# A change to a kernel

A Trainium2 kernel in raw Bass for eight cores. Each change is traced through the code before it is run; then its result is given, and at the end why.

## The inputs

From the reference program:

~~~python
D_MODEL = 1024
BATCH = 4
SEQ = 8192
DEPTH = 4
N_A = DEPTH // 2
N_B = DEPTH - N_A
EXPAND = 2
A_WIDTH = EXPAND * D_MODEL
POOL_WINDOWS = (2, 4, 8, 16)
N_POOL_GROUPS = len(POOL_WINDOWS)
GROUP_WIDTH = A_WIDTH // N_POOL_GROUPS
HEAD_DIM = 64
N_HEADS = D_MODEL // HEAD_DIM
N_KV_HEADS = max(1, N_HEADS // 8)
GQA_GROUPS = N_HEADS // N_KV_HEADS
B_WIDTH = N_HEADS * HEAD_DIM
WINDOW = 128
BLOCK = 128
N_BUCKETS = 32
MAX_DISTANCE = 128
EPS = 1e-6
NEG_INF = -1e30
def setup_inputs(seed: int = 0) -> dict:
    key = jax.random.key(seed)
    ks = jax.random.split(key, 18)
    D, E, GW = D_MODEL, A_WIDTH, GROUP_WIDTH
    nrm = jax.random.normal
    f32 = jnp.float32
    return {
        "x": nrm(ks[0], (BATCH, SEQ, D), f32),
        "c": nrm(ks[1], (BATCH, D), f32),
        "norm_g": 1.0 + 0.05 * nrm(ks[2], (DEPTH, D), f32),
        "ada_w": 0.5 * D ** -0.5 * nrm(ks[3], (DEPTH, D, 3 * D), f32),
        "ada_b": 0.02 * nrm(ks[4], (DEPTH, 3 * D), f32),
        "a_w_in": D ** -0.5 * nrm(ks[5], (N_A, D, 2 * E), f32),
        "a_w_group": GW ** -0.5 * nrm(ks[6], (N_A, N_POOL_GROUPS, GW, GW), f32),
        "a_scale": 1.0 + 0.1 * nrm(ks[7], (N_A, E), f32),
        "a_w_out": E ** -0.5 * nrm(ks[8], (N_A, E, D), f32),
        "kv_norm_g": 1.0 + 0.05 * nrm(ks[9], (D,), f32),
        "kv_ada_w": 0.5 * D ** -0.5 * nrm(ks[10], (D, 2 * D), f32),
        "kv_ada_b": 0.02 * nrm(ks[11], (2 * D,), f32),
        "w_kv": D ** -0.5 * nrm(ks[12], (D, 2 * N_KV_HEADS * HEAD_DIM), f32),
        "b_w_in": D ** -0.5 * nrm(ks[13], (N_B, D, 2 * B_WIDTH), f32),
        "b_sinks": 0.5 * nrm(ks[14], (N_B, N_HEADS), f32),
        "b_w_out": B_WIDTH ** -0.5 * nrm(ks[15], (N_B, B_WIDTH, D), f32),
        "rel_bias": 0.5 * nrm(ks[16], (N_BUCKETS, N_HEADS), f32),
        "final_g": 1.0 + 0.05 * nrm(ks[17], (D,), f32),
    }
~~~

## The kernel

This version passes the check below. Parts that the changes do not touch are left out, as marked.

~~~python
import contextlib
import math
import numpy as np
import concourse.bass as bass
import concourse.mybir as mybir
from concourse.bass_utils import run_bass_kernel_spmd
F32 = mybir.dt.float32
BF16 = mybir.dt.bfloat16
AF = mybir.ActivationFunctionType
ALU = mybir.AluOpType
D = 1024
SEQ = 8192
NB = 4
NCORES = 8
TOK = 4096
HALO = 160
NTOK = TOK + HALO
EPS = 1e-6
NEG = -30000.0
TA = 476
NA = 9
A_T0 = [t * TA for t in range(NA)]
A_T = [min(TA, NTOK - t * TA) for t in range(NA)]
GORD = (3, 2, 1, 0)
SLOT = {3: 0, 2: 1, 1: 2, 0: 3}
WO_K = tuple(g * 4 + j for g in GORD for j in range(4))
A_ST = [(l, t) for l in range(2) for t in range(NA)]
TB = 512
# ... lines 29 to 31 left out
JOBS = {}
# ... lines 33 to 38 left out
JOB_ORDER = [JOBS[(l, t, gi)] for l, t in A_ST for gi in range(4) if (l, t, gi) in JOBS]
AD_ORDER = [("ad", 0, hp) for hp in range(6)] + [j for j in JOB_ORDER if j[0] == "ad"]
# ... lines 41 to 54 left out
def build_nc():
# ... lines 56 to 59 left out
    cT = din("cT", [128, 8])
    vecs = din("vecs", [128, 80])
    adab = din("adab", [128, 112])
    ada = din("ada", [28, 128, 4096])
# ... lines 64 to 66 left out
    wo = din("wo", [2, 2, 128, 8192])
    wkv = din("wkv", [128, 2048])
    bq = din("bq", [2, 128, 8192])
    bz = din("bz", [2, 128, 8192])
    bo = din("bo", [2, 128, 8192])
    sinks = din("sinks", [128, 32])
    ebias = din("ebias", [2, 128, 2048])
    valid = din("valid", [128, 1])
    corr = din("corr", [128, 64])
    y = nc.dram_tensor("y", [128, 8, TOK], F32, kind="ExternalOutput").ap()
    xr = nc.dram_tensor("xr", [2, 128, 8, NTOK], F32, kind="Internal").ap()
    x3 = nc.dram_tensor("x3", [128, 8, TOK], F32, kind="Internal").ap()
    uscr = nc.dram_tensor("uscr", [4, 128, 4096], BF16, kind="Internal").ap()
    MM = {}
    BANK = {}
# ... lines 82 to 85 left out
    def group(key, banks):
        MM[key] = len(MM) + 1
        if banks is None:
            return
        if banks in RINGS:
            r = RINGS[banks]
            rr[banks] += 1
            banks = (r[(rr[banks] - 1) % len(r)],)
        BANK[key] = banks[0]
        BEFORE[key] = [holder[b] for b in banks if b in holder]
        for b in banks:
            holder[b] = key
    def job_groups(job, l):
        if job[0] == "f":
            for kc in range(4):
# ... lines 101 to 116 stand in the diff
                group(("z", l, t, g, j), "a")
            if gi == 1 and nx:
# ... lines 119 to 135 stand in the diff
            group(("s", i, 0, 0), (0, 1))
            group(("s", i, 0, 1), (2, 3))
        if i - 1 >= 8:
            group(("st", "F", i - 1), "p")
        for u in range(8):
            if attn and u < 7:
                group(("s", i, u + 1, 0), (0, 1))
            if 0 <= i + 1 < NI:
                group(("q", i + 1, u), "p")
# ... lines 145 to 176 left out
    RS_F = list(A_FR) + ["halo"]
# ... lines 178 to 183 left out
    RS = tally((f, n) for f in RS_F for n in range(2))
    H_F = [(f, "h") for f in A_FR] + [("halo", "kv")]
# ... lines 186 to 190 left out
    H = tally((f, c) for f in H_F for c in range(8))
# ... lines 192 to 199 left out
    GS = tally([j[1] for j in AD_ORDER if j[2] == 3])
# ... lines 201 to 208 left out
    A_IDX = {s: n for n, s in enumerate(A_ST)}
    with contextlib.ExitStack() as st_:
        def sem(name):
            return st_.enter_context(nc.semaphore(name))
        base = (nc.sbuf_base + 31) // 32 * 32
        assert base + 212800 <= nc.sbuf_usable_end
        def at(name, off, shape, dt):
            return nc.alloc_sbuf_tensor_at(name, [128] + list(shape), dt, offset=base + off)
        W = [at("W%d" % k, 16384 * k, [8192], BF16) for k in range(6)]
# ... lines 218 to 222 left out
        sS = [at("sA", 173344, [2, 16 + TA], F32), at("sB", 177280, [2, 16 + TA], F32)]
        sz = at("sz", 181536, [8, TA], BF16)
        rs = at("rs", 189728, [512], F32)
# ... lines 226 to 235 stand in the diff
        kd = at("kd", 156288, [33, 128], BF16)
        vx = at("vx", 164736, [33, 2, 65], BF16)
        hkv = at("hkv", 173344, [8, 512], BF16)
        pT = at("pT", 181536, [4, 1024], BF16)
        hx = at("hx", 181536, [8, 128], F32)
        kvw = at("kvw", 195872, [2048], BF16)
        E = at("E", 199968, [2, 2, 1024], BF16)
        cT_sb = at("cT_sb", 208160, [8], F32)
        cact = at("cact", 208192, [8], BF16)
        vecs_sb = at("vecs_sb", 208224, [80], F32)
        adab_sb = at("adab_sb", 208544, [112], F32)
        mods = at("mods", 208992, [112], F32)
        gs = at("gs", 209440, [40], F32)
        esink = at("esink", 209600, [2, 2, 2, 4], F32)
        valid_sb = at("valid_sb", 209728, [1], F32)
        corr_sb = at("corr_sb", 209760, [64], F32)
# ... lines 252 to 259 left out
        pb = st_.enter_context(nc.psum_tensor("pb", [128, 8, 512], F32))
        s_mm = sem("s_mm")
        s_acti = sem("s_acti")
        s_sq = sem("s_sq")
        s_rs = sem("s_rs")
        s_h = sem("s_h")
# ... lines 266 to 274 left out
        s_gs = sem("s_gs")
# ... lines 276 to 281 left out
        s_kv = sem("s_kv")
# ... lines 283 to 286 left out
        s_mb = sem("s_mb")
        s_rb = sem("s_rb")
        s_yf = sem("s_yf")
# ... lines 290 to 295 stand in the diff
        s_us = sem("s_us")
        s_kw = sem("s_kw")
        s_est = sem("s_est")
        s_xl = [sem("s_xl%d" % k) for k in range(2)]
        s_xst = [sem("s_xst%d" % k) for k in range(2)]
        s_bl = [sem("s_bl%d" % k) for k in range(3)]
        s_bst = [sem("s_bst%d" % k) for k in range(3)]
        s_hx = sem("s_hx")
        def emptied(key):
# ... lines 305 to 318 left out
            if k in ("k", "v"):
                return s_kv, KV[key]
# ... lines 321 to 325 left out
                return s_rb, CH[r]
            if k == "s":
                return s_ex, EX[r]
# ... lines 329 to 355 stand in the diff
            def take(key):
                for k in BEFORE[key]:
                    s_, n_ = emptied(k)
                    pe.wait_ge(s_, n_)
                return BANK[key]
            def ad(key, src):
                b = take(key)
                for n in range(4):
                    for k in range(8):
                        i_ = pe.matmul(pb[:, b, n:n + 1], lhsT=src[:, k * 512 + n * 128:k * 512 + (n + 1) * 128],
                                       rhs=cact[:, k:k + 1], start=(k == 0), stop=(k == 7))
                i_.then_inc(s_mm, 1)
            def fold(key, wu, wg, kk):
                b = take(key)
                for ic in range(4):
                    i_ = pe.matmul(pb[:, b, :], lhsT=wu[:, ic * 512 + kk * 128:ic * 512 + (kk + 1) * 128],
                                   rhs=wg[:, ic * 512:(ic + 1) * 512], start=(ic == 0), stop=(ic == 3))
                i_.then_inc(s_mm, 1)
            def stats_half(key, f, half, b, T):
                pe.wait_ge(s_sq, SQ[(f, half * 4 + 3)])
                for c in range(4):
# ... lines 377 to 402 stand in the diff
                        pe.wait_ge(s_up[g], 16)
                        pe.wait_ge(s_slot[SLOT[g]], SV[("z", 1, g)])
                    if gi == 0:
                        pe.wait_ge(s_h, H[((("A", l, t), "h"), 7)])
                    for j in range(4):
                        b = take(("u", l, t, g, j))
                        for k in range(8):
                            i_ = pe.matmul(pb[:, b, :T], lhsT=w[:, k * 512 + j * 128:k * 512 + (j + 1) * 128],
                                           rhs=h[:, k, :T], start=(k == 0), stop=(k == 7))
                        i_.then_inc(s_mm, 1)
                    for j in range(4):
                        b = take(("z", l, t, g, j))
                        for k in range(8):
                            i_ = pe.matmul(pb[:, b, :T],
                                           lhsT=w[:, 4096 + k * 512 + j * 128:4096 + k * 512 + (j + 1) * 128],
                                           rhs=h[:, k, :T], start=(k == 0), stop=(k == 7))
                        i_.then_inc(s_mm, 1)
                    if gi == 1 and nx:
                        take(("st",) + nx)
# ... lines 422 to 431 stand in the diff
                        if job[0] == "f":
                            for kc in range(4):
                                fold(("f", 1, job[1], job[2] * 4 + kc), aux[:, 0:2048], aux[:, 2048:4096], kc)
                        else:
                            ad(job, aux[:, 0:4096])
# ... lines 437 to 471 stand in the diff
                    if c % 4 == 0:
                        pe.wait_ge(s_sq, SQ[(f, c + 3)])
                    i_ = pe.matmul(pb[:, b, :], lhsT=ones[:], rhs=(xsq if c < 4 else xsq2)[:, c % 4, :],
                                   start=(c == 0), stop=(c == 7))
                i_.then_inc(s_mm, 1)
            def scores(i, u, kb):
                take(("s", i, u, kb))
                blk, hf = u // 2, u % 2
                key = 4 * (i % 8) + blk + kb
                for g in range(2):
                    i_ = pe.matmul(pb[:, 2 * kb + g, :].rearrange("p (a b) -> p a b", a=4),
# ... lines 483 to 485 left out
                i_.then_inc(s_mm, 1)
            def pv(i, u):
                take(("o", i, u))
                blk = u // 2
                pe.wait_ge(s_pt, EX[(i, u, 1)])
                for g in range(2):
                    for c in range(4):
                        for kb in range(2):
                            i_ = pe.matmul(pb[:, 4 + g, c * 128:c * 128 + 65],
# ... lines 495 to 497 left out
            def turn(i, u):
                b = take(("t", i, u))
                pe.wait_ge(s_o, UN[(i, u)])
                for c in range(4):
                    i_ = pe.transpose(out=pb[:, b, :].bitcast(BF16)[:, c * 128:(c + 1) * 128],
# ... lines 503 to 505 left out
            for i in ITEMS:
# ... lines 507 to 547 left out
                for c in range(8):
                    if 0 <= i + 1 < NI:
# ... lines 550 to 552 left out
                        for k in range(8):
                            i_ = pe.matmul(pb[:, b, :], lhsT=W[1][:, k * 1024 + c * 128:k * 1024 + (c + 1) * 128],
                                           rhs=h[:, k, :], start=(k == 0), stop=(k == 7))
                        i_.then_inc(s_mm, 1)
                    if c == 0 and attn:
                        turn(i, 7)
                if attn:
                    if i % 8 == 0:
                        pe.wait_ge(s_slot[2], SV[("o", layer_of(i))])
                    pe.wait_ge(s_mb, UN[(i, 7)])
                    for c in range(8):
                        b = take(("rb", i, c))
                        for k in range(8):
                            i_ = pe.matmul(pb[:, b, :], lhsT=W[2][:, k * 1024 + c * 128:k * 1024 + (c + 1) * 128],
                                           rhs=mb[:, k, :], start=(k == 0), stop=(k == 7))
                        i_.then_inc(s_mm, 1)
# ... lines 569 to 578 stand in the diff
            def norm(f, key, b, T):
                act.wait_ge(s_mm, MM[key])
                act.activation(out=rs[:, :T], in_=pb[:, b, :T], func=AF.Ln, bias=epsb[:], scale=1.0 / D).then_inc(s_rs, 1)
                act.wait_ge(s_rs, RS[(f, 0)])
                act.activation(out=rs[:, :T], in_=rs[:, :T], func=AF.Exp, scale=-0.5).then_inc(s_rs, 1)
            def shifted(f, c, dst, l, T):
                act.wait_ge(s_tmp, H[(f, c)])
                act.activation(out=dst[:, c, :T], in_=tmp[:, c % 2, :T], func=AF.Identity,
                               bias=mods[:, shift_col(l) + c:shift_col(l) + c + 1]).then_inc(s_h, 1)
            def fold_out(key, dst, kk):
                act.wait_ge(s_mm, MM[key])
                act.activation(out=dst[:, kk * 512:(kk + 1) * 512], in_=pb[:, BANK[key], :],
                               func=AF.Copy).then_inc(s_fo, 1)
            act.wait_ge(s_xl[0], 16)
            squares(("A", 0, 0), 0, xA[0], A_T[0])
            act.wait_ge(s_mm, MM[("sta", 0, 0)])
# ... lines 595 to 600 stand in the diff
            nfold = 0
            for l, t in A_ST:
                T = A_T[t]
                nx = next_stage(l, t)
                n = A_IDX[(l, t)]
# ... lines 606 to 613 stand in the diff
                        act.wait_ge(s_m, M[(l, t, g + 2, 1)])
                    elif n:
                        act.wait_ge(s_m, M[A_ST[n - 1] + (g - 2, 1)])
                    for j in range(4):
                        kk = g * 4 + j
                        act.wait_ge(s_mm, MM[("u", l, t, g, j)])
                        src = pb[:, BANK[("u", l, t, g, j)], :]
                        col = V_AS + l * 16 + kk
                        if t == 0:
                            act.activation(out=v[:, sl + j, 16:16 + HALO], in_=src[:, 0:HALO], func=AF.Identity,
                                           scale=vsc[:, l * 16 + kk:l * 16 + kk + 1])
                            act.activation(out=v[:, sl + j, 16 + HALO:16 + T], in_=src[:, HALO:T], func=AF.Identity,
                                           scale=vecs_sb[:, col:col + 1]).then_inc(s_u, 1)
                        else:
                            act.activation(out=v[:, sl + j, 16:16 + T], in_=src[:, :T], func=AF.Identity,
                                           scale=vecs_sb[:, col:col + 1]).then_inc(s_u, 1)
                    if gi in (1, 2) and nx:
                        if gi == 1:
                            act.wait_ge(s_xl[(n + 1) % 2], 16 * ((n + 1) // 2 + 1))
                        else:
                            act.wait_ge(s_mm, MM[("sta",) + nx])
# ... lines 635 to 641 left out
                    if JOBS.get((l, t, gi), ("",))[0] == "f":
                        _, fg, kh = JOBS[(l, t, gi)]
# ... lines 644 to 646 left out
                        for kc in range(4):
                            fold_out(("f", 1, fg, kh * 4 + kc), aux[:, 4096:6144], kc)
                if nx:
                    if nx[1] == 0:
# ... lines 651 to 660 stand in the diff
            squares("halo", 1, hx, 128)
            norm("halo", ("st", "halo"), 7, 128)
# ... lines 663 to 668 stand in the diff
                    if SQ_F[j] != "halo":
                        act.wait_ge(s_mm, MM[("st",) + (SQ_F[j] if SQ_F[j][0] == "F" else SQ_F[j][1:])])
                act.activation(out=(xsq if c < 4 else xsq2)[:, c % 4, :], in_=xB[i % 3][:, c, :],
                               func=AF.Square).then_inc(s_sq, 1)
            def expo(i, u, kb):
                act.wait_ge(s_mm, MM[("s", i, u, kb)])
                if EX[(i, u, kb)] > 2:
# ... lines 676 to 682 stand in the diff
                    expo(i, 0, 0)
                    expo(i, 0, 1)
                if i - 1 >= 8:
                    if i + 1 < NI:
                        act.wait_ge(s_tmp, H[((("B", i + 1), "h"), 7)])
                    norm(("F", i - 1), ("st", "F", i - 1), BANK[("st", "F", i - 1)], TB)
                for u in range(8):
# ... lines 690 to 696 left out
                    if u in (5, 6) and i + 2 < NI:
                        if u == 5:
                            act.wait_ge(s_bl[(i + 2) % 3], 16 * ((i + 2) // 3 + 1))
                        for c in range((u - 5) * 4, (u - 4) * 4):
                            squares_b(("B", i + 2), c, i + 2)
                if i + 2 < NI:
                    if i - 1 >= 8:
                        act.wait_ge(s_yf, YF[(i - 1, 7)])
                    elif i >= -1:
                        act.wait_ge(s_tmp, H[((("B", i + 1), "h"), 7)])
# ... lines 707 to 712 stand in the diff
                        act.activation(out=szb[:, c, :], in_=pb[:, BANK[("zb", i + 1, c)], :],
                                       func=AF.Silu).then_inc(s_zb, 1)
                    if i + 2 < 8:
# ... lines 716 to 719 left out
                        shifted((("B", i + 2), "kv"), c, hkv, 4, TB)
                if i + 2 < NI:
                    if i + 2 == 0:
                        act.wait_ge(s_ad, AD[("ad", 3, 5)])
# ... lines 724 to 727 left out
                        act.wait_ge(s_rb, CH[(i, c)])
                        squares_b(("F", i), c, i)
            act.wait_ge(s_yf, YF[(NI - 2, 7)])
# ... lines 731 to 737 stand in the diff
                              op0=ALU.mult).then_inc(s_dvi, 1)
            def ad_out(key):
                _, L, hp = key
                c0 = mod_col(L, hp)
                dve.wait_ge(s_mm, MM[key])
                dve.tensor_tensor(out=mods[:, c0:c0 + 4], in0=pb[:, BANK[key], 0:4], in1=adab_sb[:, c0:c0 + 4],
                                  op=ALU.add).then_inc(s_ad, 1)
                if hp == 3:
                    dve.wait_ge(s_ad, AD[key])
                    ng = V_NG + L * 8 if L < 4 else V_KVG
                    sc = L * 24 + 8
                    dve.scalar_tensor_tensor(out=gs[:, L * 8:(L + 1) * 8], in0=mods[:, sc:sc + 8], scalar=1.0,
                                             in1=vecs_sb[:, ng:ng + 8], op0=ALU.add, op1=ALU.mult).then_inc(s_gs, 1)
            tmps = [0]
            def scaled(f, c, x, L, T):
                if tmps[0] >= 2:
                    dve.wait_ge(s_h, tmps[0] - 1)
                tmps[0] += 1
                dve.scalar_tensor_tensor(out=tmp[:, c % 2, :T], in0=x[:, c, :T], scalar=gs[:, L * 8 + c:L * 8 + c + 1],
                                         in1=rs[:, :T], op0=ALU.mult, op1=ALU.mult).then_inc(s_tmp, 1)
            for hp in range(4):
                ad_out(("ad", 0, hp))
            dve.wait_ge(s_gs, GS[0])
# ... lines 761 to 766 stand in the diff
                n = A_IDX[(l, t)]
                x = xA[n % 2]
# ... lines 769 to 774 stand in the diff
                    if t == 0:
                        dve.memset(v[:, sl:sl + 4, 0:16], 0.0).then_inc(s_hal, 1)
                    else:
                        dve.tensor_copy(out=v[:, sl:sl + 4, 0:16], in_=uh[:, g * 4:g * 4 + 4, :]).then_inc(s_hal, 1)
                    for jp in range(2):
# ... lines 780 to 787 left out
                        src = vv
                        lo = 0
                        for k in range(g + 1):
# ... lines 791 to 793 left out
                            dst = sS[k % 2]
                            dve.tensor_tensor(out=dst[:, :, lo + d:16 + T], in0=src[:, :, lo + d:16 + T],
                                              in1=src[:, :, lo:16 + T - d], op=ALU.add).then_inc(s_sum, 1)
                            src = dst
                            lo += d
                        dve.wait_ge(s_sum, SUM[(l, t, g, jp, g)])
                        if t == 0:
                            cols = src[:, :, 16 + HALO:32 + HALO]
                            dve.tensor_tensor(out=cols, in0=cols,
                                              in1=corr_sb[:, g * 16:(g + 1) * 16].unsqueeze(1).to_broadcast([128, 2, 16]),
# ... lines 804 to 806 left out
                        dve.scalar_tensor_tensor(out=yb[:, :, 16:16 + T], in0=src[:, :, 16:16 + T], scalar=1.0 / w,
                                                 in1=vv[:, :, 16:16 + T], op0=ALU.mult, op1=ALU.subtract).then_inc(s_y, 1)
                        dve.wait_ge(s_z, Z[(l, t, g, 2 * jp + 1)])
                        if n and gi == 0 and jp == 0:
                            dve.wait_ge(s_mm, MM[("res",) + A_ST[n - 1] + (7,)])
# ... lines 812 to 820 stand in the diff
                    gc = gate_col(l) + c
                    dve.wait_ge(s_mm, MM[("res", l, t, c)])
                    dve.scalar_tensor_tensor(out=x[:, c, :T], in0=pb[:, BANK[("res", l, t, c)], :T],
                                             scalar=mods[:, gc:gc + 1], in1=x[:, c, :T],
                                             op0=ALU.mult, op1=ALU.add).then_inc(s_res, 1)
                if nx:
# ... lines 827 to 856 stand in the diff
            dve.wait_ge(s_kv, KV[("v", -1)])
            dve.tensor_scalar(out=vx[:, 0, :, :].rearrange("p a b -> p (a b)"),
                              in0=vx[:, 0, :, :].rearrange("p a b -> p (a b)"),
                              scalar1=valid_sb[:, 0:1], scalar2=None, op0=ALU.mult).then_inc(s_vm, 1)
# ... lines 861 to 880 left out
            def gate(i, u):
                blk, hf = u // 2, u % 2
# ... lines 883 to 892 left out
            for i in ITEMS:
# ... lines 894 to 928 left out
                def residual(c):
                    gc = gate_col(layer_of(i)) + c
                    dve.wait_ge(s_mm, MM[("rb", i, c)])
                    dve.scalar_tensor_tensor(out=xB[i % 3][:, c, :], in0=pb[:, BANK[("rb", i, c)], :],
                                             scalar=mods[:, gc:gc + 1], in1=xB[i % 3][:, c, :],
                                             op0=ALU.mult, op1=ALU.add).then_inc(s_rb, 1)
# ... lines 935 to 941 left out
            dve.wait_ge(s_rs, RS[(("F", NI - 1), 1)])
# ... lines 943 to 946 left out
        def _(pool):
            pool.memset(ident[:], 0.0).then_inc(s_pooli, 1)
            pool.wait_ge(s_pooli, 1)
            pool.affine_select(out=ident[:], in_=ident[:], pattern=[[-1, 128]], compare_op=ALU.not_equal, fill=1.0,
# ... lines 951 to 987 stand in the diff
                if job[0] == "f":
                    _, g, kh = job
                    pool.dma_start(out=aux[:, 0:2048], in_=wuT[1, g][:, kh * 2048:(kh + 1) * 2048]).then_inc(s_aux, 16)
                    pool.dma_start(out=aux[:, 2048:4096], in_=wgr[1, g]).then_inc(s_aux, 16)
                else:
                    _, L, hp = job
                    pool.dma_start(out=aux[:, 0:4096], in_=ada[L * 6 + hp]).then_inc(s_aux, 16)
            for n in range(14):
                job_in(n)
            for g in GORD:
# ... lines 998 to 1014 stand in the diff
            pool.dma_start(out=W[1][:], in_=bz[1]).then_inc(s_slot[1], 16)
            pool.wait_ge(s_mm, MM[("rb", 7, 7)])
# ... lines 1017 to 1025 stand in the diff
                src = xT if l == 0 else xr[0]
                if l == 1:
                    k = A_IDX[(0, t)]
                    sp.wait_ge(s_xst[k % 2], 32 * (k // 2 + 1))
                if n >= 2:
                    sp.wait_ge(s_xst[n % 2], 32 * (n // 2))
                    sp.wait_ge(s_xl[n % 2], 16 * (n // 2))
                sp.dma_start(out=xA[n % 2][:, :, :T], in_=src[:, :, A_T0[t]:A_T0[t] + T]).then_inc(s_xl[n % 2], 16)
            def x_out(n):
                l, t = A_ST[n]
                T = A_T[t]
                for half in range(2):
                    sp.wait_ge(s_res, RES[(l, t, half * 4 + 3)])
# ... lines 1039 to 1044 stand in the diff
                for gi, g in enumerate(GORD):
                    if JOBS.get((l, t, gi), ("",))[0] == "f":
                        _, fg, kh = JOBS[(l, t, gi)]
                        nfold += 1
                        sp.wait_ge(s_fo, FO[("f", 1, fg, kh * 4 + 3)])
                        sp.dma_start(out=uscr[fg][:, kh * 2048:(kh + 1) * 2048], in_=aux[:, 4096:6144]).then_inc(s_us, 16)
                    if (l, t) == (0, NA - 1):
                        if gi == 0:
                            sp.wait_ge(s_us, 16 * 8)
                        sp.wait_ge(s_mm, MM[("u", 0, t, g, 3)])
                        sp.dma_start(out=W[SLOT[g]][:, 0:4096], in_=uscr[g]).then_inc(s_up[g], 16)
                if (l, t) == (1, NA - 1):
                    sp.wait_ge(s_xst[0], 32 * 9)
                    sp.dma_start(out=est[:], in_=ebias[0]).then_inc(s_est, 16)
                    sp.wait_ge(s_mm, MM[("z", 1, t, 0, 3)])
                    sp.wait_ge(s_xst[1], 32 * 8)
                    sp.dma_start(out=xB[0][:], in_=xr[1][:, :, HALO:HALO + TB]).then_inc(s_bl[0], 16)
# ... lines 1062 to 1068 left out
            def b_in(i):
                t0 = (i % 8) * TB
# ... lines 1071 to 1132 left out
    vecs = np.concatenate([fm(norm_g[l]) for l in range(4)] + [fm(kv_norm_g), fm(final_g)]
                          + [fm(a_scale[l]) for l in range(2)], axis=1)
    adab = np.concatenate([fm(ada_b[l]) for l in range(4)] + [fm(kv_ada_b)], axis=1)
    sk = f32(b_sinks).reshape(2, 2, 2, 4).transpose(0, 2, 1, 3)
    sinks = np.ascontiguousarray(np.broadcast_to(sk.reshape(1, 32), (128, 32)))
    ada = [pkn(ada_w[l][:, p * 512:(p + 1) * 512], 8) for l in range(4) for p in range(6)]
# ... lines 1139 to 1142 left out
    wo = np.empty((2, 2, 128, 8192), np.float32)
# ... lines 1144 to 1149 left out
        for half in range(2):
# ... lines 1151 to 1162 left out
        b, half = core // 2, core % 2
# ... lines 1164 to 1169 left out
        corr = np.ones((4, 16), np.float32)
# ... lines 1171 to 1188 left out
    res = run_bass_kernel_spmd(nc, in_maps, core_ids=list(range(NCORES)))
    out = np.empty((NB, SEQ, D), np.float32)
    for core in range(NCORES):
        b, half = core // 2, core % 2
# ... lines 1193 to 1195 left out
~~~

## The check

Each version is built for the chip and then run in the instruction-level simulator with its race detector on. The run must end, and the outputs must be finite and agree with the reference within bounds. A version can fail by a data race, a semaphore race, a deadlock, NaN or inf, wrong values, a read of memory that it has not written, or a refusal by the build. The simulator fills memory that was never written with NaN and refuses most reads of bytes that still belong to an earlier tile.

## Change 1, to the kernel above

~~~diff
--- before.py
+++ after.py
@@ -101,16 +101,21 @@
                 group(("f", 1, job[1], job[2] * 4 + kc), "a")
         else:
             group(job, "a")
+    group(("sta", 0, 0), None)
+    group(("st", 0, 0), (7,))
+    for kc in range(8):
+        group(("f", 0, GORD[0], kc), "a")
     for hp in range(4):
         group(("ad", 0, hp), "a")
-    group(("sta", 0, 0), None)
-    group(("st", 0, 0), (7,))
     for l, t in A_ST:
         nx = next_stage(l, t)
         for gi, g in enumerate(GORD):
-            if (l, t) == (0, 0):
+            if (l, t) == (0, 0) and gi:
                 for kc in range(8):
                     group(("f", 0, g, kc), "a")
+            if (l, t) == (0, 0) and gi == 2:
+                group(("ad", 0, 4), "a")
+                group(("ad", 0, 5), "a")
             for j in range(4):
                 group(("u", l, t, g, j), "a")
             for j in range(4):
@@ -119,17 +124,16 @@
                 group(("sta",) + nx, None)
             if gi == 2 and nx:
                 group(("st",) + nx, (7,))
-            if (l, t) == (0, 0) and gi == 1:
-                group(("ad", 0, 4), "a")
-                group(("ad", 0, 5), "a")
             if (l, t, gi) in JOBS:
                 job_groups(JOBS[(l, t, gi)], l)
         for c in range(8):
+            if (l, t) == (1, NA - 1) and c == 4:
+                group(("sta", "halo"), None)
+                group(("st", "halo"), (7,))
+            if (l, t) == (1, NA - 1) and c == 6:
+                group(("k", -1), (7,))
+                group(("v", -1), (7,))
             group(("res", l, t, c), "a")
-    group(("sta", "halo"), None)
-    group(("st", "halo"), (7,))
-    group(("k", -1), "p")
-    group(("v", -1), "p")
     for i in ITEMS:
         attn = i >= 0
         if attn:
@@ -226,10 +230,10 @@
         tmp = at("tmp", 191776, [2, 512], F32)
         aux = at("aux", 195872, [6144], BF16)
         xB = [at("xB%d" % k, 16384 * (3 + k), [8, 512], F32) for k in range(3)]
-        q = at("q", 98304, [2, 8, 512], BF16)
-        szb = at("szb", 114688, [8, 512], BF16)
-        xsq2 = at("xsq2", 122880, [4, 512], BF16)
-        est = at("est", 98304, [2048], F32)
+        q = at("q", 102400, [2, 8, 512], BF16)
+        szb = at("szb", 118784, [8, 512], BF16)
+        xsq2 = at("xsq2", 98304, [4, 512], BF16)
+        est = at("est", 102400, [2048], F32)
         mb = at("mb", 141056, [8, 512], BF16)
         pe_ = at("pe", 149248, [2, 1024], BF16)
         otm = at("otm", 153344, [2, 512], BF16)
@@ -290,6 +294,7 @@
         s_pooli = sem("s_pooli")
         s_vo = sem("s_vo")
         s_init = sem("s_init")
+        s_ct = sem("s_ct")
         s_slot = [sem("s_slot%d" % k) for k in range(6)]
         s_up = [sem("s_up%d" % g) for g in range(4)]
         s_aux = sem("s_aux")
@@ -329,27 +334,26 @@
             if k == "o":
                 return s_o, UN[r]
             return s_mb, UN[r]
-        SV = {}
+        B0 = {0: 0, 1: 0, 2: 32, 3: 64}
+        SV = {"shift": 32, "gate": 64, "scale": 32}
         for g in GORD:
-            b0 = 32 if g == 0 else 0
-            SV[("z", 0, g)] = b0 + 16
-            SV[("z", 1, g)] = b0 + 32
-        SV["scale"] = 32
-        SV[("wo", 0, 0)], SV[("wo", 1, 0)] = 64 + 16, 64 + 32
-        SV["shift"], SV["gate"] = 32, 64
-        SV[("wo", 0, 1)], SV[("wo", 1, 1)] = 64 + 16, 64 + 32
+            for l in range(2):
+                SV[("z", l, g)] = B0[SLOT[g]] + 16 * (l + 1)
+        for l in range(2):
+            for half in range(2):
+                SV[("wo", l, half)] = 32 + 16 * (l + 1)
         for L in (2, 3):
             for n, k in enumerate(("q", "z", "o")):
-                SV[(k, L)] = 32 + 16 * (L - 1)
-        AUXV = {("first", 3): 32, ("first", 1): 64}
+                SV[(k, L)] = B0[n] + 32 + 16 * (L - 1)
+        AUXV = {("first", 3): 32, ("first", 0): 64}
         n_ = 64
         for j in JOB_ORDER:
             n_ += 32 if j[0] == "f" else 16
             AUXV[j] = n_
         def fold_src(g):
-            if g in (3, 1):
+            if g in (3, 0):
                 return aux, s_aux, AUXV[("first", g)]
-            return W[4], s_slot[4], 32 if g == 2 else 64
+            return (W[4], s_slot[4], 32) if g == 2 else (W[5], s_slot[5], 32)
         block = st_.enter_context(nc.Block())
         @block.tensor
         def _(pe):
@@ -377,26 +381,47 @@
                     i_ = pe.matmul(pb[:, b, :T], lhsT=ones[:], rhs=xsq[:, c, :T],
                                    start=(half == 0 and c == 0), stop=(half == 1 and c == 3))
                 i_.then_inc(s_mm, 1)
+            def k_group(i, T):
+                b = take(("k", i))
+                for k in range(8):
+                    i_ = pe.matmul(pb[:, b, :T], lhsT=kvw[:, k * 128:(k + 1) * 128], rhs=hkv[:, k, :T],
+                                   start=(k == 0), stop=(k == 7))
+                i_.then_inc(s_mm, 1)
+            def v_group(i, T):
+                b = take(("v", i))
+                for blk in range(T // 128):
+                    for k in range(8):
+                        i_ = pe.matmul(pb[:, b, blk * 128:(blk + 1) * 128], lhsT=hkv[:, k, blk * 128:(blk + 1) * 128],
+                                       rhs=kvw[:, 1024 + k * 128:1024 + (k + 1) * 128], start=(k == 0), stop=(k == 7))
+                i_.then_inc(s_mm, 1)
+            def fold_group(g):
+                src, s_, n_ = fold_src(g)
+                pe.wait_ge(s_, n_)
+                for kc in range(8):
+                    fold(("f", 0, g, kc), src[:, (kc // 4) * 2048:(kc // 4 + 1) * 2048], src[:, 4096:6144], kc % 4)
+            pe.wait_ge(s_pooli, 3)
+            stats_half(None, ("A", 0, 0), 0, 7, A_T[0])
+            stats_half(None, ("A", 0, 0), 1, 7, A_T[0])
+            fold_group(GORD[0])
             pe.wait_ge(s_acti, 1)
             for hp in range(4):
                 if hp == 0:
-                    pe.wait_ge(s_slot[5], SV["shift"])
+                    pe.wait_ge(s_slot[3], SV["shift"])
                 if hp == 2:
-                    pe.wait_ge(s_slot[3], SV["scale"])
-                ad(("ad", 0, hp), W[5 if hp < 2 else 3][:, (hp % 2) * 4096:(hp % 2 + 1) * 4096])
-            pe.wait_ge(s_pooli, 3)
-            stats_half(None, ("A", 0, 0), 0, 7, A_T[0])
-            stats_half(None, ("A", 0, 0), 1, 7, A_T[0])
+                    pe.wait_ge(s_slot[2], SV["scale"])
+                ad(("ad", 0, hp), W[3 if hp < 2 else 2][:, (hp % 2) * 4096:(hp % 2 + 1) * 4096])
             for l, t in A_ST:
                 T = A_T[t]
                 nx = next_stage(l, t)
                 for gi, g in enumerate(GORD):
                     w = W[SLOT[g]]
                     if (l, t) == (0, 0):
-                        src, s_, n_ = fold_src(g)
-                        pe.wait_ge(s_, n_)
-                        for kc in range(8):
-                            fold(("f", 0, g, kc), src[:, (kc // 4) * 2048:(kc // 4 + 1) * 2048], src[:, 4096:6144], kc % 4)
+                        if gi:
+                            fold_group(g)
+                        if gi == 2:
+                            pe.wait_ge(s_slot[3], SV["gate"])
+                            for hp in (4, 5):
+                                ad(("ad", 0, hp), W[3][:, (hp % 2) * 4096:(hp % 2 + 1) * 4096])
                         pe.wait_ge(s_fo, FO[("f", 0, g, 7)])
                         pe.wait_ge(s_slot[SLOT[g]], SV[("z", 0, g)])
                     if (l, t) == (1, 0):
@@ -422,10 +447,6 @@
                         stats_half(None, ("A",) + nx, 0, 7, A_T[nx[1]])
                     if gi == 2 and nx:
                         stats_half(None, ("A",) + nx, 1, 7, A_T[nx[1]])
-                    if (l, t) == (0, 0) and gi == 1:
-                        pe.wait_ge(s_slot[5], SV["gate"])
-                        for hp in (4, 5):
-                            ad(("ad", 0, hp), W[5][:, (hp % 2) * 4096:(hp % 2 + 1) * 4096])
                     if (l, t, gi) in JOBS:
                         job = JOBS[(l, t, gi)]
                         pe.wait_ge(s_aux, AUXV[job])
@@ -437,35 +458,32 @@
                 if t == 0:
                     pe.wait_ge(s_slot[4], SV[("wo", l, 0)])
                     pe.wait_ge(s_slot[5], SV[("wo", l, 1)])
-                for c in range(8):
-                    b = take(("res", l, t, c))
-                    for n, kk in enumerate(WO_K):
+                def out(c, lo, hi):
+                    b = take(("res", l, t, c)) if lo == 0 else BANK[("res", l, t, c)]
+                    for n in range(lo, hi):
+                        kk = WO_K[n]
                         if c == 0 and n % 2 == 0:
                             pe.wait_ge(s_m, M[(l, t, kk // 4, (kk % 4) // 2)])
                         w = W[4 + kk // 8]
                         i_ = pe.matmul(pb[:, b, :T], lhsT=w[:, (kk % 8) * 1024 + c * 128:(kk % 8) * 1024 + (c + 1) * 128],
                                        rhs=m[:, kk, :T], start=(n == 0), stop=(n == 15))
-                    i_.then_inc(s_mm, 1)
-            def k_group(i, T):
-                b = take(("k", i))
-                for k in range(8):
-                    i_ = pe.matmul(pb[:, b, :T], lhsT=kvw[:, k * 128:(k + 1) * 128], rhs=hkv[:, k, :T],
-                                   start=(k == 0), stop=(k == 7))
-                i_.then_inc(s_mm, 1)
-            def v_group(i, T):
-                b = take(("v", i))
-                for blk in range(T // 128):
-                    for k in range(8):
-                        i_ = pe.matmul(pb[:, b, blk * 128:(blk + 1) * 128], lhsT=hkv[:, k, blk * 128:(blk + 1) * 128],
-                                       rhs=kvw[:, 1024 + k * 128:1024 + (k + 1) * 128], start=(k == 0), stop=(k == 7))
-                i_.then_inc(s_mm, 1)
-            take(("st", "halo"))
-            stats_half(None, "halo", 0, 7, 128)
-            stats_half(None, "halo", 1, 7, 128)
-            pe.wait_ge(s_kw, 16)
-            pe.wait_ge(s_h, H[(("halo", "kv"), 7)])
-            k_group(-1, 128)
-            v_group(-1, 128)
+                        if n == 15:
+                            i_.then_inc(s_mm, 1)
+                out(0, 0, 12)
+                out(1, 0, 12)
+                out(0, 12, 16)
+                out(1, 12, 16)
+                for c in range(2, 8):
+                    if (l, t) == (1, NA - 1) and c == 4:
+                        take(("st", "halo"))
+                        stats_half(None, "halo", 0, 7, 128)
+                        stats_half(None, "halo", 1, 7, 128)
+                    if (l, t) == (1, NA - 1) and c == 6:
+                        pe.wait_ge(s_kw, 16)
+                        pe.wait_ge(s_h, H[(("halo", "kv"), 7)])
+                        k_group(-1, 128)
+                        v_group(-1, 128)
+                    out(c, 0, 16)
             def norm_sum(key, f):
                 b = take(key)
                 for c in range(8):
@@ -569,10 +587,8 @@
             norm_sum(("st", "F", NI - 1), ("F", NI - 1))
         @block.scalar
         def _(act):
-            act.wait_ge(s_init, 16 * 6)
+            act.wait_ge(s_ct, 16)
             act.activation(out=cact[:], in_=cT_sb[:], func=AF.Silu).then_inc(s_acti, 1)
-            es = esink[:].rearrange("p a b c d -> p (a b c d)")
-            act.activation(out=es, in_=es, func=AF.Exp).then_inc(s_acti, 1)
             def squares(f, half, x, T):
                 for c in range(half * 4, half * 4 + 4):
                     act.activation(out=xsq[:, c % 4, :T], in_=x[:, c, :T], func=AF.Square).then_inc(s_sq, 1)
@@ -595,6 +611,11 @@
             squares(("A", 0, 0), 1, xA[0], A_T[0])
             act.wait_ge(s_pooli, 4)
             norm(("A", 0, 0), ("st", 0, 0), 7, A_T[0])
+            act.wait_ge(s_init, 16 * 5)
+            es = esink[:].rearrange("p a b c d -> p (a b c d)")
+            act.activation(out=es, in_=es, func=AF.Exp).then_inc(s_acti, 1)
+            for kc in range(8):
+                fold_out(("f", 0, GORD[0], kc), W[SLOT[GORD[0]]], kc)
             act.wait_ge(s_ad, AD[("ad", 0, 1)])
             for c in range(8):
                 shifted((("A", 0, 0), "h"), c, h, 0, A_T[0])
@@ -606,8 +627,9 @@
                 for gi, g in enumerate(GORD):
                     sl = (g % 2) * 4
                     if (l, t) == (0, 0):
-                        for kc in range(8):
-                            fold_out(("f", 0, g, kc), W[SLOT[g]], kc)
+                        if gi:
+                            for kc in range(8):
+                                fold_out(("f", 0, g, kc), W[SLOT[g]], kc)
                         if gi == 0:
                             act.wait_ge(s_dvi, 2)
                     if gi >= 2:
@@ -651,10 +673,11 @@
                         act.wait_ge(s_ad, AD[("ad", 1, 5)])
                     for c in range(8):
                         shifted((("A",) + nx, "h"), c, h, nx[0], A_T[nx[1]])
-            for hb in range(2):
+            def table(hb):
                 act.wait_ge(s_est, 16 * (hb + 1))
-                act.wait_ge(s_mm, MM[JOB_ORDER[-1]])
                 act.activation(out=E[:, hb, :, :].rearrange("p a b -> p (a b)"), in_=est[:], func=AF.Exp).then_inc(s_eb, 1)
+            act.wait_ge(s_mm, MM[JOB_ORDER[-1]])
+            table(0)
             act.wait_ge(s_hx, 16)
             squares("halo", 0, hx, 128)
             act.wait_ge(s_mm, MM[("sta", "halo")])
@@ -663,6 +686,7 @@
             act.wait_ge(s_ad, AD[("ad", 4, 3)])
             for c in range(8):
                 shifted(("halo", "kv"), c, hkv, 4, 128)
+            table(1)
             def squares_b(f, c, i):
                 if c == 0:
                     j = SQ_F.index(f) - 1
@@ -676,7 +700,6 @@
                     act.wait_ge(s_pt, EX[(i, u, kb)] - 2)
                 act.activation(out=pe_[:, kb, :], in_=pb[:, 2 * kb:2 * kb + 2, :].rearrange("p a b -> p (a b)"),
                                func=AF.Exp, scale=0.125).then_inc(s_ex, 1)
-            act.wait_ge(s_xst[1], 32 * 9)
             for i in ITEMS:
                 attn = i >= 0
                 if attn:
@@ -707,6 +730,8 @@
                     norm(("B", i + 2), ("st", i + 2), BANK[("st", i + 2)], TB)
                 if attn and i + 1 < NI:
                     act.wait_ge(s_mb, UN[(i, 7)])
+                if i == -1:
+                    act.wait_ge(s_xst[1], 32 * 9)
                 for c in range(8):
                     if 0 <= i + 1 < NI:
                         act.wait_ge(s_mm, MM[("zb", i + 1, c)])
@@ -731,7 +756,7 @@
             norm(("F", NI - 1), ("st", "F", NI - 1), BANK[("st", "F", NI - 1)], TB)
         @block.vector
         def _(dve):
-            dve.wait_ge(s_init, 16 * 6)
+            dve.wait_ge(s_init, 16 * 5)
             dve.wait_ge(s_pooli, 2)
             dve.tensor_copy(out=identb[:], in_=ident[:]).then_inc(s_dvi, 1)
             dve.tensor_scalar(out=vsc[:], in0=vecs_sb[:, V_AS:V_AS + 32], scalar1=valid_sb[:, 0:1], scalar2=None,
@@ -761,6 +786,19 @@
             dve.wait_ge(s_rs, RS[(("A", 0, 0), 1)])
             for c in range(8):
                 scaled((("A", 0, 0), "h"), c, xA[0], 0, A_T[0])
+            def kv_out(i, T):
+                t0 = 0 if i < 0 else 4 * i + 1
+                nb = T // 128
+                dve.wait_ge(s_mm, MM[("k", i)])
+                dve.tensor_copy(out=kd[:, t0:t0 + nb, :],
+                                in_=pb[:, BANK[("k", i)], :T].rearrange("p (a b) -> p a b", a=nb)).then_inc(s_kv, 1)
+            def v_out(i, T):
+                t0 = 0 if i < 0 else 4 * i + 1
+                nb = T // 128
+                dve.wait_ge(s_mm, MM[("v", i)])
+                dve.tensor_copy(out=vx[:, t0:t0 + nb, :, 0:64],
+                                in_=pb[:, BANK[("v", i)], :T].rearrange("p (a g d) -> p a g d", a=nb, g=2)
+                                ).then_inc(s_kv, 1)
             for l, t in A_ST:
                 T = A_T[t]
                 nx = next_stage(l, t)
@@ -769,6 +807,9 @@
                 for gi, g in enumerate(GORD):
                     sl = (g % 2) * 4
                     w = 2 ** (g + 1)
+                    if (l, t) == (0, 0) and gi == 2:
+                        ad_out(("ad", 0, 4))
+                        ad_out(("ad", 0, 5))
                     first = M[(l, t, g, 0)]
                     if first > 1:
                         dve.wait_ge(s_m, first - 1)
@@ -812,9 +853,6 @@
                         dve.wait_ge(s_y, Y[(l, t, g, jp)])
                         dve.tensor_tensor(out=m[:, g * 4 + 2 * jp:g * 4 + 2 * jp + 2, :T], in0=yb[:, :, 16:16 + T],
                                           in1=sz[:, sl + 2 * jp:sl + 2 * jp + 2, :T], op=ALU.mult).then_inc(s_m, 1)
-                    if (l, t) == (0, 0) and gi == 1:
-                        ad_out(("ad", 0, 4))
-                        ad_out(("ad", 0, 5))
                     if JOBS.get((l, t, gi), ("",))[0] == "ad":
                         ad_out(JOBS[(l, t, gi)])
                 def residual(c):
@@ -827,30 +865,23 @@
                     dve.wait_ge(s_rs, RS[(("A",) + nx, 1)])
                     if nx[1] == 0:
                         dve.wait_ge(s_gs, GS[nx[0]])
-                for c in range(8):
+                for c in range(8 if nx else 0):
                     if nx:
                         scaled((("A",) + nx, "h"), c, xA[(n + 1) % 2], nx[0], A_T[nx[1]])
                     if c >= 2:
                         residual(c - 2)
-                residual(6)
-                residual(7)
-            def kv_out(i, T):
-                t0 = 0 if i < 0 else 4 * i + 1
-                nb = T // 128
-                dve.wait_ge(s_mm, MM[("k", i)])
-                dve.tensor_copy(out=kd[:, t0:t0 + nb, :],
-                                in_=pb[:, BANK[("k", i)], :T].rearrange("p (a b) -> p a b", a=nb)).then_inc(s_kv, 1)
-            def v_out(i, T):
-                t0 = 0 if i < 0 else 4 * i + 1
-                nb = T // 128
-                dve.wait_ge(s_mm, MM[("v", i)])
-                dve.tensor_copy(out=vx[:, t0:t0 + nb, :, 0:64],
-                                in_=pb[:, BANK[("v", i)], :T].rearrange("p (a g d) -> p a g d", a=nb, g=2)
-                                ).then_inc(s_kv, 1)
-            dve.wait_ge(s_rs, RS[("halo", 1)])
-            dve.wait_ge(s_gs, GS[4])
-            for c in range(8):
-                scaled(("halo", "kv"), c, hx, 4, 128)
+                if nx:
+                    residual(6)
+                    residual(7)
+                else:
+                    for c in range(4):
+                        residual(c)
+                    dve.wait_ge(s_rs, RS[("halo", 1)])
+                    dve.wait_ge(s_gs, GS[4])
+                    for c in range(8):
+                        scaled(("halo", "kv"), c, hx, 4, 128)
+                    for c in range(4, 8):
+                        residual(c)
             kv_out(-1, 128)
             dve.wait_ge(s_vo, 1)
             v_out(-1, 128)
@@ -951,37 +982,39 @@
                                base=0, channel_multiplier=1).then_inc(s_pooli, 1)
             pool.memset(ones[:], 1.0).then_inc(s_pooli, 1)
             pool.memset(epsb[:], EPS).then_inc(s_pooli, 1)
-            for hp in range(2):
-                pool.dma_start(out=W[5][:, hp * 4096:(hp + 1) * 4096], in_=ada[hp]).then_inc(s_slot[5], 16)
-            for hp in range(2):
-                pool.dma_start(out=W[3][:, hp * 4096:(hp + 1) * 4096], in_=ada[2 + hp]).then_inc(s_slot[3], 16)
             def fold_in(g):
                 dst, s_, n_ = fold_src(g)
                 pool.dma_start(out=dst[:, 0:4096], in_=wuT[0, g]).then_inc(s_, 16)
                 pool.dma_start(out=dst[:, 4096:6144], in_=wgr[0, g]).then_inc(s_, 16)
             def z_in(l, g):
                 pool.dma_start(out=W[SLOT[g]][:, 4096:8192], in_=wz[l, g]).then_inc(s_slot[SLOT[g]], 16)
+            def ada_in(slot, hp0):
+                for hp in range(2):
+                    pool.dma_start(out=W[slot][:, hp * 4096:(hp + 1) * 4096], in_=ada[hp0 + hp]).then_inc(s_slot[slot], 16)
+            pool.wait_ge(s_xl[0], 16)
             fold_in(3)
+            ada_in(3, 0)
+            ada_in(2, 2)
             z_in(0, 3)
             fold_in(2)
             z_in(0, 2)
+            fold_in(1)
             pool.wait_ge(s_mm, MM[("ad", 0, 1)])
-            for hp in range(2):
-                pool.dma_start(out=W[5][:, hp * 4096:(hp + 1) * 4096], in_=ada[4 + hp]).then_inc(s_slot[5], 16)
+            ada_in(3, 4)
+            pool.wait_ge(s_mm, MM[("ad", 0, 3)])
+            z_in(0, 1)
             pool.wait_ge(s_mm, MM[("f", 0, 3, 7)])
-            fold_in(1)
-            z_in(0, 1)
+            fold_in(0)
+            pool.wait_ge(s_mm, MM[("f", 0, 1, 7)])
+            pool.dma_start(out=W[5][:], in_=wo[0, 1]).then_inc(s_slot[5], 16)
+            pool.wait_ge(s_mm, MM[("ad", 0, 5)])
+            z_in(0, 0)
             pool.wait_ge(s_mm, MM[("f", 0, 2, 7)])
-            fold_in(0)
-            z_in(0, 0)
-            pool.wait_ge(s_mm, MM[("ad", 0, 5)])
-            pool.dma_start(out=W[5][:], in_=wo[0, 1]).then_inc(s_slot[5], 16)
-            pool.wait_ge(s_mm, MM[("f", 0, 0, 7)])
             pool.dma_start(out=W[4][:], in_=wo[0, 0]).then_inc(s_slot[4], 16)
             def job_in(n):
                 job = JOB_ORDER[n]
                 if n == 0:
-                    pool.wait_ge(s_mm, MM[("f", 0, 1, 7)])
+                    pool.wait_ge(s_mm, MM[("f", 0, 0, 7)])
                 else:
                     pj = JOB_ORDER[n - 1]
                     pool.wait_ge(s_mm, MM[("f", 1, pj[1], pj[2] * 4 + 3)] if pj[0] == "f" else MM[pj])
@@ -998,17 +1031,24 @@
                 pool.wait_ge(s_mm, MM[("z", 0, NA - 1, g, 3)])
                 z_in(1, g)
             pool.wait_ge(s_mm, MM[("res", 0, NA - 1, 7)])
+            pool.wait_ge(s_xl[0], 16 * (A_IDX[(1, 1)] // 2 + 1))
             pool.dma_start(out=W[5][:], in_=wo[1, 1]).then_inc(s_slot[5], 16)
             pool.dma_start(out=W[4][:], in_=wo[1, 0]).then_inc(s_slot[4], 16)
             for n in range(14, len(JOB_ORDER)):
                 job_in(n)
-            for k, g, src in ((0, 3, bq), (1, 2, bz), (2, 1, bo)):
-                pool.wait_ge(s_mm, MM[("z", 1, NA - 1, g, 3)])
-                pool.dma_start(out=W[k][:], in_=src[0]).then_inc(s_slot[k], 16)
+            pool.wait_ge(s_mm, MM[("z", 1, NA - 1, 3, 3)])
+            pool.dma_start(out=W[0][:], in_=bq[0]).then_inc(s_slot[0], 16)
             pool.wait_ge(s_mm, MM[JOB_ORDER[-1]])
             pool.dma_start(out=kvw[:], in_=wkv).then_inc(s_kw, 16)
             pool.wait_ge(s_m, M[(1, NA - 1, 0, 1)])
             pool.memset(vx[:].rearrange("p a b c -> p (a b c)"), 1.0).then_inc(s_vo, 1)
+            pool.wait_ge(s_mm, MM[("z", 1, NA - 1, 1, 3)])
+            pool.wait_ge(s_hx, 16)
+            pool.wait_ge(s_bl[0], 16)
+            pool.dma_start(out=W[1][:], in_=bz[0]).then_inc(s_slot[1], 16)
+            for k in (1, 2):
+                pool.wait_ge(s_bl[k], 16)
+            pool.dma_start(out=W[2][:], in_=bo[0]).then_inc(s_slot[2], 16)
             pool.wait_ge(s_mm, MM[("q", 7, 7)])
             pool.dma_start(out=W[0][:], in_=bq[1]).then_inc(s_slot[0], 16)
             pool.wait_ge(s_mm, MM[("zb", 7, 7)])
@@ -1017,9 +1057,6 @@
             pool.dma_start(out=W[2][:], in_=bo[1]).then_inc(s_slot[2], 16)
         @block.sync
         def _(sp):
-            for dst, src in ((cT_sb, cT), (vecs_sb, vecs), (adab_sb, adab), (valid_sb, valid), (corr_sb, corr)):
-                sp.dma_start(out=dst[:], in_=src).then_inc(s_init, 16)
-            sp.dma_start(out=esink[:].rearrange("p a b c d -> p (a b c d)"), in_=sinks).then_inc(s_init, 16)
             def x_in(n):
                 l, t = A_ST[n]
                 T = A_T[t]
@@ -1039,6 +1076,11 @@
                     sp.dma_start(out=xr[l][:, half * 4:half * 4 + 4, A_T0[t]:A_T0[t] + T],
                                  in_=xA[n % 2][:, half * 4:half * 4 + 4, :T]).then_inc(s_xst[n % 2], 16)
             x_in(0)
+            sp.dma_start(out=cT_sb[:], in_=cT).then_inc(s_ct, 16)
+            for dst, src in ((vecs_sb, vecs), (adab_sb, adab), (valid_sb, valid), (corr_sb, corr)):
+                sp.dma_start(out=dst[:], in_=src).then_inc(s_init, 16)
+            sp.dma_start(out=esink[:].rearrange("p a b c d -> p (a b c d)"), in_=sinks).then_inc(s_init, 16)
+            sp.wait_ge(s_slot[2], SV["scale"])
             x_in(1)
             nfold = 0
             for n, (l, t) in enumerate(A_ST):
~~~

### Trace

1. Hunks in order.
 - Group order: `st`(0,0) and the eight folds of group 3 come before `ad` 0-3; `ad` 4,5 move to gi 2; for (1,8), `st halo` sits before res 4, and `k`,-1 and `v`,-1 before res 6, both now on bank 7.
 - Layout: q 102400, szb 118784, xsq2 98304, est 102400.
 - New semaphore `s_ct`.
 - `SV`, `AUXV` and `fold_src` are renumbered.
 - PE: `k_group`/`v_group` move up, plus `fold_group`, the start order, gate in W[3], and `out(c, lo, hi)`.
 - ACT: `s_ct`, sink exp later, early `fold_out`, split `table`, `s_xst[1]` wait moved to i == -1.
 - DVE: `s_init` 80, `kv_out`/`v_out` defined earlier, `ad_out` 4,5 at gi 2, last-stage residual order.
 - Pool: load order and new waits.
 - SP: x_in(0) first, small loads after it, x_in(1) behind `s_slot[2]`.

2. Layout. q is 16384 bytes, 102400 to 118784; szb 8192, to 126976; xsq2 4096, 98304 to 102400; est 8192, to 110592. The span 98304 to 126976 is the one used before. q[0] and est share bytes. Can q[0] be written while `table(1)` reads est? q(0,u) needs h of item 0, which ACT's `shifted` writes after `table(1)` on ACT's strict FIFO queue. That closes it. The offsets of xA are left out. The code waits `s_xst[0]` 288 before the est load, and ACT waits `s_est` before any xsq2 write, so that range is covered if xA[0] lies at the bottom. The `s_xst[1]` wait at i == -1 stands before the first szb write.

3. Semaphore values. Slot 3 (g=0): `ada_in(3, 0)` 32, `ada_in(3, 4)` 64, `z_in(0, 0)` 80 = B0[3]+16. Slot 2 (g=1): 32, then 48 = 32+16, then 64, then bo[0] at 32+32+16 = 80. Slots 0 and 1: 16, 32, 48. W[4] and W[5]: fold 32, wo 48, wo 64. `s_aux`: 32 for group 3, 64 for group 0. `s_init`: five DMAs give 80, and cT counts on `s_ct`. All agree.

4. Start overlaps. Does the gate load into W[3] meet ada 0,1 still being read? `pool.wait_ge(s_mm, MM[("ad", 0, 1)])` stands before it. Does `fold_out` of group 0 overwrite the gate weights in W[3][0:4096]? It waits for folds of gi 3, which PE issues after `ad` 4,5 at gi 2; matmuls complete in program order. `fold_out` of group 1 overwrites scale in W[2] only after gi 2 folds, past `ad` 2,3. W[5] takes wo[0,1] after fold (0,1,7), W[4] takes wo[0,0] after fold (0,2,7), and aux takes group 0 after fold (0,3,7). Each source is protected.

5. Start progress. PE: stats, fold 3 (aux 32), then ad. ACT: cact, squares, norm, `s_init`, sinks, `fold_out`; nothing there needs ad. DVE: ad 0-3, then `scaled` after `s_rs`. Pool's first wait, `s_xl[0]` 16, is met by x_in(0), SP's first DMA. SP's wait on `s_slot[2]` 32 is met by Pool loads that depend only on x_in(0). At gi 2, DVE waits for `ad` 4, which PE issues after group 1's folds from W[5], loaded early. No cycle here.

6. `out`. Trips are `out(0, 0, 12)`, `out(1, 0, 12)`, `out(0, 12, 16)`, `out(1, 12, 16)`, then 2..7 whole. The increment fires only at n == 15, so res 0 precedes res 1 as in MM. The `s_m` waits at c == 0 cover n = 0..10 before res 1 reads those m, and n = 12, 14 come before the tail of res 1. The two open accumulations sit in two ring banks; the Trainium skill's PSUM page limits a `first_mm` clear to its own bank, so they do not disturb each other.

7. Last A stage, PE order: res 0-3, halo stats, res 4, 5, `k_group(-1, 128)`, `v_group(-1, 128)`, res 6, 7. The halo stats need hx; the SP lines that load it are left out. Bank 7 holders: `st halo`, then `group(("k", -1), (7,))`, then `group(("v", -1), (7,))`. (7,) is the form `st` uses; for the second, `BEFORE[key] = [holder[b] for b in banks if b in holder]` gives [("k", -1)].

8. What does `v_group` wait for? `take(("v", -1))` runs `s_, n_ = emptied(k); pe.wait_ge(s_, n_)`, and `if k in ("k", "v"): return s_kv, KV[key]`. So PE stands until the DVE copy of k(-1) has incremented `s_kv`. The KV tally is left out, but a first count is at least 1, and no `s_kv` increment is printed ahead of `kv_out(-1, 128)`.

9. When does DVE issue that copy? In the stage loop's else branch: residual 0-3, wait `RS[("halo", 1)]`, eight `scaled`, then `for c in range(4, 8): residual(c)`. Only after the loop ends comes `kv_out(-1, 128)`. Moving the definitions of `kv_out`/`v_out` up did not move the call.

10. By hand: residual 4 and 5 pass, as PE issued res 4, 5 before `k_group`. residual(6) does `dve.wait_ge(s_mm, MM[("res", l, t, c)])` with c = 6. In group order k(-1), v(-1), res 6 take consecutive numbers K, K+1, K+2. PE has finished k, so `s_mm` = K, and it stands in take(v) for `s_kv`. DVE needs K+2, which comes only after PE passes v (K+1). PE waits on DVE and DVE on PE.

11. Can anything else raise `s_kv` or `s_mm`? In the printed code `s_kv` is incremented only by `kv_out` and `v_out`, and `s_mm` only by PE. Both queues run in program order, so neither can skip ahead. The old version took k and v after all eight res groups, by which time DVE could drain res 6, 7 and reach `kv_out`.

12. Remaining places. Pool's new waits on `s_hx` and `s_bl[0..2]` come behind this stall; xB[1] and xB[2] reuse W[4] and W[5], so they need res 7. `vx` memset waits `s_m` of the last m, and `v_out` waits `s_vo`, unchanged. hkv overlays sA/sB, which DVE has finished before the halo `scaled` whose `s_tmp` ACT awaits.

13. Weighing: no unordered access was found in the printed start or stage code. The cycle of steps 8-10 is on every schedule and on every core: PE in take of v(-1) on bank 7, DVE in residual(6). The forecast is a deadlock at the last A stage, before any y is stored.

Verdict before the run: it deadlocks (chance of passing: 4 in 100).

### Result

The version deadlocked.

~~~text
DeadlockException: Deadlock detected!
simulate(): machine quiescent with 5 timeline(s) still parked — deadlock:
  Core 0: DVE waits for PE, PE waits for DVE.
  Core 0: DVE is stuck at I-24435 (EventSemaphore, just before kernel.py:861): s_mm (Sem100) is 849 and must be >= 851. PE I-9381 (Matmult, kernel.py:394) would add 1, but comes 8 instructions after I-9373, where PE is stuck; 938 more instructions would add to it.
  Core 0: PE is stuck at I-9373 (EventSemaphore, just before kernel.py:394): s_kv (Sem121) is 0 and must be >= 1. DVE I-24440 (TensorCopy, kernel.py:793) would add 1, but comes 5 instructions after I-24435, where DVE is stuck; 17 more instructions would add to it.
  Core 0: PL is stuck at I-27273 (EventSemaphore, just before kernel.py:1051): s_bl1 (Sem152) is 0 and must be >= 16. SP I-27459 (DMACopy, kernel.py:1120) would add 16, but comes 5 instructions after I-27454, where SP is stuck; 4 more instructions would add to it.
  Core 0: SP is stuck at I-27454 (EventSemaphore, just before kernel.py:1076): s_res (Sem120) is 142 and must be >= 144. DVE I-24436 (TensorScalarPtr, kernel.py:861) would add 1, but comes 1 instruction after I-24435, where DVE is stuck; 1 more instruction would add to it.
  Core 0: ACT is stuck at I-19744 (EventSemaphore, just before kernel.py:597): s_mm (Sem100) is 849 and must be >= 853. PE I-9381 (Matmult, kernel.py:394) would add 1, but comes 8 instructions after I-9373, where PE is stuck; 938 more instructions would add to it.
~~~

## Trying a fix

Step 10 found it: PE holds at s_kv 0 of 1 in the take of v(-1), DVE at s_mm 849 of 851 in residual(6). ACT, SP and Pool trail behind. With k and v kept on bank 7, the repair must empty bank 7 before residual(6), keeping PE's new order.

~~~diff
--- before.py
+++ after.py
@@ -881,9 +881,11 @@
                     for c in range(8):
                         scaled(("halo", "kv"), c, hx, 4, 128)
-                    for c in range(4, 8):
-                        residual(c)
-            kv_out(-1, 128)
-            dve.wait_ge(s_vo, 1)
-            v_out(-1, 128)
+                    residual(4)
+                    residual(5)
+                    kv_out(-1, 128)
+                    dve.wait_ge(s_vo, 1)
+                    v_out(-1, 128)
+                    residual(6)
+                    residual(7)
             dve.wait_ge(s_kv, KV[("v", -1)])
             dve.tensor_scalar(out=vx[:, 0, :, :].rearrange("p a b -> p (a b)"),
~~~

DVE now follows PE's order: res 4, 5, k, v, res 6, 7. The copy of k needs only k, and s_vo comes from Pool before its s_hx and s_bl waits, so the cycle opens; all counts stay. The new risk is kd or vx being written while res 6 and 7 still read m, whose offset is left out but likely lies below kd. Faults in the B stage, which PE and DVE never reached, may also show. Chance of passing: 75 in 100.

The patched version passed the check.

The pass confirms that DVE can copy k and v out before residual(6), and that the left-out layout, on which the forecast guessed, brings no fault the check sees; the patched version was not run on a chip. It cures the fault and keeps PE's early k and v and their shared bank 7. In exchange, DVE issues residual 6 and 7 only behind both copies and the `s_vo` wait. The stages after the stall passed too.

## Why change 1 failed

The rule is in `take`: a group on a bank that is already held waits until the holder has been emptied, here by the vector engine. Each queue issues in program order, so that engine has to reach the emptying copy before it waits for the group held in `take` or for any group that PE issues after it. Before the change, `k_group` and `v_group` stood after the last res group in PE's program, which matched DVE's order. The waits are semaphore instructions of the kernel itself, so a chip would hang too.

The trace in hindsight. The trace's forecast was right, and steps 8 to 10 decided it. Step 12 is false in part: it puts all of Pool's new waits on `s_hx` and `s_bl[0..2]` behind the stall, but the message has Pool parked at `s_bl1`, so its waits on `s_hx` and `s_bl[0]`, which stand earlier in its program, were already met. Step 5 is loose in calling `s_xl[0]` Pool's first wait, since `pool.wait_ge(s_pooli, 1)` comes before it; neither slip touches the cycle. Step 8's KV value rested on left-out lines; the message confirms the 1. The failing run showed that the start and the stages before (1, 8) do not stall. It did not settle the layout and later overlaps of steps 2 and 12; the patched version passes with them kept.

To carry over. When a matmul group is moved ahead of others and given a bank that an earlier group holds, find the engine that empties that bank and check that its program reaches the emptying copy before it waits for the group that needs the bank or for any group the matmul queue issues after that one.
